# A change to a kernel

A Trainium2 kernel in raw Bass. Each change is traced through the code before it is run; then its result is given, and at the end why.

## The inputs

From the reference program:

~~~python
D_MODEL = 1024
BATCH = 1
SEQ = 256
DEPTH = 2
CHUNK = 64
N_META = 16
BLOCK = 128
N_MIXERS = 3
HEAD_DIM = 64
N_HEADS = D_MODEL // HEAD_DIM
N_KV_HEADS = 4
KV_GROUP = N_HEADS // N_KV_HEADS
KV_DIM = N_KV_HEADS * HEAD_DIM
WINDOW = 128
WINDOW_CHUNKS = WINDOW // CHUNK
ROPE_THETA = 10000.0
D_LRU = D_MODEL
LRU_BLOCK = 256
N_LRU_BLOCKS = D_LRU // LRU_BLOCK
CONV_WIDTH = 4
LRU_C = 8.0
D_FF = 2816
RMS_EPS = 1e-6
N_SB = len(range(0, DEPTH, N_MIXERS))
N_SWA = len(range(1, DEPTH, N_MIXERS))
N_LRU = len(range(2, DEPTH, N_MIXERS))
kernel_name = "hybrid_chunk_causal_sb_swa_rglru_macaron"
_drawn_inputs = setup_inputs
def setup_inputs(seed: int = 0) -> dict:
    key = jax.random.key(seed)
    ks = jax.random.split(key, 20)
    def nrm(k, shape, fan_in):
        return jax.random.normal(k, shape, jnp.float32) * fan_in ** -0.5
    u = jax.random.uniform(ks[18], (N_LRU, D_LRU), jnp.float32, minval=0.9, maxval=0.999)
    a_base = u ** (1.0 / LRU_C)
    lru_lambda = jnp.log(a_base) - jnp.log1p(-a_base)
    return {
        "x": jax.random.normal(ks[0], (BATCH, SEQ, D_MODEL), jnp.float32),
        "meta_tokens": jax.random.normal(ks[1], (N_META, D_MODEL), jnp.float32),
        "norm_g": 1.0 + 0.05 * jax.random.normal(ks[2], (DEPTH, 6, D_MODEL), jnp.float32),
        "ffn_w_gate": nrm(ks[3], (DEPTH, 2, D_MODEL, D_FF), D_MODEL),
        "ffn_w_up": nrm(ks[4], (DEPTH, 2, D_MODEL, D_FF), D_MODEL),
        "ffn_w_down": nrm(ks[5], (DEPTH, 2, D_FF, D_MODEL), D_FF),
        "sb_w_in": nrm(ks[6], (N_SB, D_MODEL, 3 * D_MODEL), D_MODEL),
        "sb_w_out": nrm(ks[7], (N_SB, D_MODEL, D_MODEL), D_MODEL),
        "swa_w_in": nrm(ks[8], (N_SWA, D_MODEL, D_MODEL + 2 * KV_DIM), D_MODEL),
        "swa_sinks": 0.5 * jax.random.normal(ks[9], (N_SWA, N_HEADS), jnp.float32),
        "swa_w_out": nrm(ks[10], (N_SWA, D_MODEL, D_MODEL), D_MODEL),
        "lru_w_in": nrm(ks[11], (N_LRU, D_MODEL, 2 * D_LRU), D_MODEL),
        "lru_conv_w": nrm(ks[12], (N_LRU, CONV_WIDTH, D_LRU), CONV_WIDTH),
        "lru_conv_b": 0.01 * jax.random.normal(ks[13], (N_LRU, D_LRU), jnp.float32),
        "lru_w_a": nrm(ks[14], (N_LRU, N_LRU_BLOCKS, LRU_BLOCK, LRU_BLOCK), LRU_BLOCK),
        "lru_b_a": 0.01 * jax.random.normal(ks[15], (N_LRU, D_LRU), jnp.float32),
        "lru_w_x": nrm(ks[16], (N_LRU, N_LRU_BLOCKS, LRU_BLOCK, LRU_BLOCK), LRU_BLOCK),
        "lru_b_x": 0.01 * jax.random.normal(ks[17], (N_LRU, D_LRU), jnp.float32),
        "lru_lambda": lru_lambda,
        "lru_w_out": nrm(ks[19], (N_LRU, D_LRU, D_MODEL), D_LRU),
    }
def setup_inputs(seed=0):
    import zlib
    import numpy as np
    out = dict(_drawn_inputs(seed))
    spreads = {}
    factors = {'swa_sinks': 8.0}
    for name, (base, spread) in spreads.items():
        noise = np.random.default_rng([zlib.crc32(name.encode()), seed]).standard_normal(out[name].shape)
        drawn = base * np.exp(spread * noise) if base else spread * noise
        out[name] = __import__('jax').numpy.asarray(drawn.astype(out[name].dtype))
    for name, factor in factors.items():
        out[name] = (out[name] * factor).astype(out[name].dtype)
    return out
~~~

## The kernel

This version passes the check below. Parts that the changes do not touch are left out, as marked.

~~~python
from contextlib import ExitStack
import numpy as np
import concourse.bass as bass
from concourse import mybir
P = 128
D = 1024
KT = D // P
SEQ = 256
META = 16
L = META + SEQ
DEPTH = 2
FF = 2816
HD = 64
NH = D // HD
NKV = 4
GROUP = NH // NKV
# ... lines 17 to 23 left out
SLOTS = 4
HALF = PW // 2
SB_KEY = [0, 128, L - P]
# ... lines 27 to 35 stand in the diff
               ("rot", P), ("cos", L), ("sin", L)):
    CONST[_n] = (_at, _at + _w)
    _at += _w
CONST_W = _at
FEW = 2 * P
# ... lines 41 to 47 left out
        self.u, self.kind, self.g0, self.n_in, self.n_out = u, kind, g0, n_in, n_out
# ... lines 49 to 55 left out
def plan():
    subs, g = [], 0
    for u, (kind, n_in, n_out) in enumerate([("ffn", 22, 11), ("sb", 12, 4), ("ffn", 22, 11),
                                             ("ffn", 22, 11), ("swa", 6, 4), ("ffn", 22, 11)]):
        subs.append(Sub(u, kind, g, n_in, n_out, META if u == 5 else 0, META if u >= 4 else 0))
        g += n_in + n_out
    return subs, g
SUBS, PANELS = plan()
# ... lines 64 to 69 stand in the diff
    ctx = ExitStack()
    with ctx:
        def sb(name, shape, dt=F32):
            return ctx.enter_context(nc.sbuf_tensor(name, shape, dt))
        def sem(name):
            return ctx.enter_context(nc.semaphore(name))
        ps = ctx.enter_context(nc.psum_tensor("ps", [P, 8, 512], F32))
        const = sb("const", [P, CONST_W])
# ... lines 78 to 81 left out
        y_hi = sb("y_hi", [P, KT, L], F32R)
        y_lo = sb("y_lo", [P, KT, L], F32R)
        fT = sb("fT", [P, KT, L])
        sq = sb("sq", [P, KT, L])
        gains = sb("gains", [P, DEPTH * 6 * KT])
        sinks = sb("sinks", [P, NH])
# ... lines 88 to 95 left out
        g_rows = sb("g_rows", [DEPTH * 6 * KT, P])
        s_row = sb("s_row", [1, NH])
# ... lines 98 to 104 left out
        with ExitStack() as over:
            def mix_sb(name, shape, dt=F32):
                return over.enter_context(nc.sbuf_tensor(name, shape, dt))
            qkv = mix_sb("qkv", [P, 3 * KT, L])
# ... lines 109 to 112 left out
            w = mix_sb("w", [P, 3, SB_W])
        with ExitStack() as over:
# ... lines 115 to 127 stand in the diff
            snk = swa_sb("snk", [P, 2, 2, GROUP])
            den = swa_sb("den", [P, 2, 2, GROUP])
            inv = swa_sb("inv", [P, 2, 2, GROUP])
        def cst(name, rows=P, a=0, b=None):
            lo, hi = CONST[name]
            return const[0:rows, lo + a:(hi if b is None else lo + b)]
        def spread(ap, n, t0):
            return ap[:, t0:L].unsqueeze(1).broadcast_to([P, n, L - t0])
        def x_rows(t):
            return t[:].rearrange("p a b -> p (a b)")[:, 0:2 * D].rearrange("p (a n) -> p a n", a=2)
        def meta_rows(t):
            return t[0:META].rearrange("p a b -> p (a b)")[:, 0:D]
        few_landed = sem("few_landed")
        const_in_sem = sem("const_landed")
        x_landed = sem("x_landed")
        small_landed = sem("small_landed")
# ... lines 144 to 147 left out
        small_T = sem("small_T")
        small_ready = sem("small_ready")
# ... lines 150 to 172 left out
        pre_var = sem("pre_var")
        pre_log = sem("pre_log")
# ... lines 175 to 180 stand in the diff
        z_ready = sem("z_ready")
        e_abs = sem("e_abs")
# ... lines 183 to 188 left out
        o_done = sem("o_done")
        oh_ready = sem("oh_ready")
        ol_ready = sem("ol_ready")
        rot_done = sem("rot_done")
        rs_ready = sem("rs_ready")
        rc_ready = sem("rc_ready")
        roped = sem("roped")
        s_done = sem("s_done")
        s_ready = sem("s_ready")
        top_ready = sem("top_ready")
        p_exp = sem("p_exp")
        stat = sem("stat")
        snk_sum = sem("snk_sum")
        snk_exp = sem("snk_exp")
        p_ready = sem("p_ready")
        pt_done = sem("pt_done")
        pt_saved = sem("pt_saved")
        pt16_saved = sem("pt16_saved")
# ... lines 207 to 211 left out
        drained_before = [sum(t.n_in for t in SUBS[:u] if t.kind != "ffn") for u in range(7)]
        def steps(eng, n, body):
            if n >= 8:
                with eng.Fori(0, n // 4) as it:
                    for i in range(4):
                        body(i, it)
                rest = range(n // 4 * 4, n)
            else:
                rest = range(n)
            for i in rest:
                body(i, 0)
# ... lines 223 to 226 left out
        def _(sp_eng):
            sp_eng.dma_start(x_rows(sq), x_in.rearrange("(a p) d -> p a d", p=P)).then_inc(x_landed, 16)
            def load(g, more, src):
                if g >= RAW_SLOTS:
                    sp_eng.wait_ge(lo_ready, 2 * (g - RAW_SLOTS + 1) + 2 * more)
                sp_eng.dma_start(raw[:, g % RAW_SLOTS, :].rearrange("p (k n) -> p k n", n=src.shape[-1]), src)\
                      .then_inc(raw_landed[g % RAW_SLOTS], 16)
            def columns(wt, i):
                return wt.rearrange("(k p) n -> p k n", p=P)[:, :, bass.ds(256 * i, 256)]
            def rows(wt, i):
                return wt.rearrange("(r c p) n -> p r c n", c=2, p=P)[:, bass.ds(i, 1)].rearrange(
                    "p r c n -> p (r c) n")
            def pairs(lo, n, body):
                with sp_eng.Fori(0, n // 2) as it:
                    for c in range(2):
                        body(lo + c, 2 * it, 2 * it + c)
                if n % 2:
                    body(lo + n - 1, 0, n - 1)
            for t in SUBS:
                if t.kind == "ffn":
# ... lines 247 to 252 stand in the diff
                            load(3, 2 * it - 2, columns(w_up[0, 0], it))
                    else:
                        with sp_eng.Fori(0, 11) as it:
                            load(t.g0, 2 * it, columns(w_gate[t.layer, j], it))
                            load(t.g0 + 1, 2 * it, columns(w_up[t.layer, j], it))
# ... lines 258 to 264 stand in the diff
                a, half = n // 2, n % 2
                if n % 2 == 0:
                    sp_eng.wait_ge(out_a, n // 2 + 1)
                else:
                    sp_eng.wait_ge(out_d, n // 2 + 1)
                sp_eng.dma_start(out_v[a, :, 512 * half:512 * half + 512],
                                 x_rows(sq)[:, a, 512 * half:512 * half + 512]).then_inc(out_stored, 16)
            sp_eng.wait_ge(out_stored, 64)
        @block.gpsimd
        def _(pool):
# ... lines 275 to 284 stand in the diff
                if g >= PANELS:
                    return
                a.wait_ge(raw_landed[g % RAW_SLOTS], 16 * (g // RAW_SLOTS + 1) + 32 * it)
                if g >= SLOTS:
                    a.wait_ge(panel_done, g - SLOTS + 1 + 4 * it)
                for c in range(2):
                    part = slice(c * HALF, (c + 1) * HALF)
                    nc.scalar.copy(w_hi[:, g % SLOTS, part], raw[:, g % RAW_SLOTS, part]).then_inc(hi_ready, 1)
            def split_y(b):
                t0 = SUBS[b].t_in
                for d in range(KT):
                    a.wait_ge(x_ready, KT * b + d + 1)
                    nc.scalar.activation(y_hi[:, d, t0:L], xT[:, d, t0:L], ACT.Copy,
                                         scale=gains[:, SUBS[b].pre + d:SUBS[b].pre + d + 1]).then_inc(yh_ready, 1)
# ... lines 299 to 304 stand in the diff
                    nc.scalar.activation(fT[:, 4 * c:4 * c + 4, t0:L], xT[:, 4 * c:4 * c + 4, t0:L],
                                         ACT.Square).then_inc(x_sq, 1)
                conv_hi(SUBS[b].g0 + 3)
                a.wait_ge(pre_var, b + 1)
                nc.scalar.activation(pre_ln[:, t0:L], pre_ms[:, t0:L], ACT.Ln).then_inc(pre_log, 1)
                a.wait_ge(pre_log, b + 1)
                nc.scalar.activation(rms_inv[:, t0:L], pre_ln[:, t0:L], ACT.Exp, scale=-0.5).then_inc(rms_ready, 1)
# ... lines 312 to 325 stand in the diff
                if t.kind == "ffn":
                    base = pairs_before[t.u]
# ... lines 328 to 339 left out
                elif t.kind == "sb":
# ... lines 341 to 344 left out
                    for st in range(NH + 5):
# ... lines 346 to 348 left out
                        if 3 <= st < NH + 3:
                            h = st - 3
                            a.wait_ge(d_ready, h + 1)
                            nc.scalar.activation(w[:, h % 3], w[:, h % 3], ACT.Exp).then_inc(w_ready, 1)
                        if st < NH:
                            a.wait_ge(e_exp, st + 1)
                            nc.scalar.activation(e[:, st % 2], e[:, st % 2], ACT.Ln, bias=1.0).then_inc(e_ln, 1)
                        if st >= 5 and (st - 5) % 2 == 1:
                            q = (st - 5) // 2
# ... lines 358 to 393 stand in the diff
                steps(a, n_split(t), lambda i, it: conv_hi(t.g_out + i + 4, it))
                k = t.u
                t0 = t.t_out
                for n in range(3):
                    a.wait_ge(f_done, KT * k + 2 * n + 2)
                    b0 = BANK_OUT[2 * n]
# ... lines 400 to 417 left out
        def _(v):
# ... lines 419 to 462 left out
            for t in SUBS:
                if t.kind == "ffn":
                    base = pairs_before[t.u]
                    t0 = t.t_in
                    def in_step(i, it):
                        j = i // 2
                        b0 = BANK_IN[i % 4][0]
# ... lines 470 to 474 left out
                        else:
# ... lines 476 to 482 left out
                                                    h_hi[:, bass.ds(2 * j + 4 * it, 2), t0:L].bitcast(F32),
                                                    ALU.subtract).then_inc(hl_ready, 1)
# ... lines 485 to 495 stand in the diff
                    v.wait_ge(const_in_sem, 16)
                    for st in range(NH + 6):
                        if st == 2:
                            for n in range(1, 6, 2):
                                v.wait_ge(v_turned, n + 1)
# ... lines 501 to 523 left out
                        if 3 <= st < NH + 3:
                            h = st - 3
                            v.wait_ge(c_done, h + 1)
                            if h >= 3:
                                v.wait_ge(o_done, h - 2)
                            nc.vector.tensor_tensor(w[:, h % 3], z[:, h % 4], ps[:, 2 + h % 2, 0:SB_W],
                                                    ALU.subtract).then_inc(d_ready, 1)
                        if st >= 6 and (st - 6) % 2 == 0 and (st - 6) // 2 < 8:
                            q = (st - 6) // 2
                            v.wait_ge(oh_ready, q + 1)
# ... lines 534 to 573 stand in the diff
                        nc.vector.tensor_tensor(top[:, q], top[:, q], sk, ALU.max).then_inc(stat, 1)
                        v.wait_ge(stat, 6 * gq + 3)
                        nc.vector.tensor_scalar(neg[:, q], top[:, q], -1.0, None, ALU.mult).then_inc(top_ready, 1)
                        v.wait_ge(top_ready, gq + 1)
                        nc.vector.tensor_tensor(snk[:, q], neg[:, q], sk, ALU.add).then_inc(snk_sum, 1)
                    def normalise(gq):
                        q = gq % 2
                        v.wait_ge(snk_exp, gq + 1)
                        v.wait_ge(p_exp, 8 * gq + 8)
                        nc.vector.tensor_tensor(den[:, q], tot[:, q], snk[:, q], ALU.add).then_inc(stat, 1)
                        v.wait_ge(stat, 6 * gq + 4)
                        nc.vector.reciprocal(inv[:, q], den[:, q]).then_inc(stat, 2)
                        v.wait_ge(stat, 6 * gq + 6)
# ... lines 587 to 618 stand in the diff
                v.wait_ge(f_sq, 5 * k + 2)
                nc.vector.tensor_tensor(sq[:, 0:2, t0:L], sq[:, 0:2, t0:L], sq[:, 2:4, t0:L],
                                        ALU.add).then_inc(f_acc, 1)
                v.wait_ge(f_acc, 2 * k + 1)
                nc.vector.tensor_tensor(sq[:, 0, t0:L], sq[:, 0, t0:L], sq[:, 1, t0:L], ALU.add).then_inc(f_acc, 1)
# ... lines 624 to 661 left out
        def _(pe):
            def three(dst, slot, col, yh, yl, first, last):
                pc = slice(col, col + P)
                nc.tensor.matmul(dst, w_lo[:, slot, pc], yh, start=first, stop=False)
# ... lines 666 to 678 stand in the diff
                                             x_rows(sq)[:, c, P * d:P * d + P], cst("ident"))
                mm.then_inc(x_turned, 1)
            for t in SUBS:
                t0 = t.t_in
                head = HEAD if t.u else 1
                for k in range(KT):
                    if k == KT - 1 and t.u:
                        pe.wait_ge(x_acc, 3 * t.u + 3)
                        nc.tensor.matmul(ps[:, BANK_PRE, t0:L], cst("ones"), fT[:, 0, t0:L],
                                         start=True, stop=True).then_inc(pre_sum, 1)
# ... lines 689 to 708 left out
                    else:
                        pe.wait_ge(yl_ready, KT * t.u + k + 1)
                        for i in range(head):
                            g = t.g0 + i
                            for c in range(2):
                                mm = three(ps[:, BANK_IN[i][c], t0:L], g % SLOTS, 256 * k + P * c,
                                           y_hi[:, k, t0:L], y_lo[:, k, t0:L], False, True)
                            mm.then_inc(panel_done, 1)
                def in_panel(i, it):
                    g = t.g0 + i
                    pe.wait_ge(lo_ready, 2 * g + 2 + 8 * it)
                    if i < 3:
                        pass
                    elif i == 3:
                        pe.wait_ge(pre_var, t.u + 1)
                    elif t.kind == "ffn":
                        done, n = (gate_ready, h_ready)[i % 2], pairs_before[t.u] + (i - 4) // 2 + 1
                        pe.wait_ge(done, n + 2 * it)
                    else:
                        pe.wait_ge(proj_drained, drained_before[t.u] + i - 3 + 4 * it)
                    for c in range(2):
                        for k in range(KT):
# ... lines 731 to 736 stand in the diff
                    pe.wait_ge(x_acc, 3)
# ... lines 738 to 744 stand in the diff
                        r = slice(HD * (h % 2), HD * (h % 2) + HD)
                        if h >= 2:
                            pe.wait_ge(z_ready, h - 1)
                        for n in range(3):
                            q0, k0 = SB_Q0[n], SB_KEY[n]
                            mm = nc.tensor.matmul(ps[:, h % 2, SB_COL[n]:SB_COL[n] + L - q0],
                                                  qkv[r, KT + h // 2, k0:k0 + P], qkv[r, h // 2, q0:L],
                                                  start=True, stop=True)
                        mm.then_inc(z_done, 1)
# ... lines 754 to 769 left out
                    def values(h):
                        pe.wait_ge(w_ready, h + 1)
                        q = h // 2
                        if h == 0:
                            pe.wait_ge(v_saved_a, 3)
                            pe.wait_ge(v_saved_d, 3)
                        if q >= 2:
                            pe.wait_ge(ol_ready, q - 1)
                        r = slice(HD * (h % 2), HD * (h % 2) + HD)
                        for n in range(3):
                            mm = nc.tensor.matmul(ps[r, 4 + q % 2, SB_Q0[n]:L], v_tok[:, n, HD * h:HD * h + HD],
                                                  w[:, h % 3, SB_COL[n]:SB_COL[n] + L - SB_Q0[n]],
                                                  start=(n == 0), stop=(n == 2), skip_group_check=True)
                        mm.then_inc(o_done, 1)
# ... lines 784 to 787 left out
                    for n in range(6):
                        for c in range(4):
                            mm = nc.tensor.transpose(
                                ps[:, 2 + n, P * c:P * c + P],
                                qkv[:, 2 * KT + 4 * (n % 2) + c, SB_KEY[n // 2]:SB_KEY[n // 2] + P], cst("ident"))
                        mm.then_inc(v_turned, 1)
                    for st in range(2, NH + 4):
                        if st < NH:
                            scores(st)
                        if 2 <= st < NH + 2:
                            running_sums(st - 2)
# ... lines 799 to 880 stand in the diff
                    g = t.g_out + i
# ... lines 882 to 886 left out
                    for d in range(KT):
                        if first and t.kind == "ffn" and d % 2 == 0:
                            pe.wait_ge((gate_ready, h_ready)[d // 2 % 2], pairs_before[t.u] + 10 + d // 4)
                        for c in range(2):
                            mm = three(ps[:, BANK_OUT[d], t0:L], g % SLOTS, D * c + P * d,
# ... lines 892 to 908 left out
                        mm = nc.tensor.matmul(ps[:, BANK_POST, t0:L], cst("ones"), sq[:, d, t0:L],
                                              start=(d == 0), stop=(d == 7))
# ... lines 911 to 926 left out
def constants():
# ... lines 928 to 932 left out
    for n in range(3):
        q = np.arange(SB_Q0[n], L)
        key = SB_KEY[n] + p
        seen = (key[:, None] < q[None, :]) & (key[:, None] >= (256 if n == 2 else 0))
        part("mask_sb")[:, SB_COL[n]:SB_COL[n] + len(q)] = np.where(seen, 0, HIDDEN)
    part("tri")[:] = p[:, None] >= p[None, :]
# ... lines 939 to 945 stand in the diff
        part("mask_sw")[:, SW_COL[n]:SW_COL[n] + len(key)] = np.where(seen, 0, HIDDEN)
    first = p % HD < HD // 2
# ... lines 948 to 972 left out
~~~

## The check

Each version is built for the chip and then run in the instruction-level simulator with its race detector on. The run must end, and the outputs must be finite and agree with the reference within bounds. A version can fail by a data race, a semaphore race, a deadlock, NaN or inf, wrong values, a read of memory that it has not written, or a refusal by the build. The simulator fills memory that was never written with NaN and refuses most reads of bytes that still belong to an earlier tile. The race detector takes semaphore waits and drains, with what follows from them, as order. Queue order serves between TensorE's matmuls and transposes, except in the row-tile case below; on another engine it does not order a compute instruction's write after an earlier compute instruction's read, whatever the distance. It also counts as data races, when nothing orders them, two engines on one PSUM bank and 32-partition quadrant, reads included; two matmuls from different row tiles of one tiling mode into one bank and quadrant; and two Pool instructions in which different Q7 cores both read or both write the same 16 partitions, the cores being counted from each operand's start partition. A wait on an engine's compute instruction covers its earlier compute instructions. Most reads of SBUF or PSUM bytes last written under another tensor's name are refused, padding included.

## Change 1, to the kernel above

~~~diff
--- before.py
+++ after.py
@@ -27,9 +27,14 @@
 SB_Q0 = [0, 128, 256]
 SB_COL = [0, 272, 416]
 SB_W = 432
-SW_KEYS = [144, 272]
+SW_TOKENS = [list(range(144)), list(range(META)) + list(range(80, L))]
+SW_RUNS = [(0, 0, 144), (144, 0, META), (160, 80, 192)]
+SW_KEYS = [len(t) for t in SW_TOKENS]
 SW_COL = [0, 144]
-SW_W = 416
+SW_W = 352
+SW_WIN = [(0, 0, 0), (0, 16, 112), (1, 0, 0), (1, 80, 48)]
+SWA_PANELS = [4, 0, 1, 2, 3, 5]
+SW_LAG = 7
 CONST = {}
 _at = 0
 for _n, _w in (("ident", P), ("ones", P), ("mask_sb", SB_W), ("tri", P), ("mask_sw", SW_W),
@@ -64,6 +69,9 @@
 BANK_IN = [(0, 1), (2, 3), (4, 5), (6, 7)]
 BANK_OUT = [4, 5, 6, 7, 0, 1, 2, 3]
 BANK_POST, BANK_PRE = 6, 7
+SW_BANK = [4, 5, 2, 3]
+ROT_BANK = [4, 6, 4, 6, 0]
+ROPE_AT = {0: 2, 4: 3, 8: 4}
 HEAD = 3
 def build(nc, x_in, meta_in, norm_g, w_gate, w_up, w_down, sb_w_in, sb_w_out,
           swa_w_in, swa_sinks, swa_w_out, const_in, out):
@@ -115,13 +123,13 @@
             def swa_sb(name, shape, dt=F32):
                 return over.enter_context(nc.sbuf_tensor(name, shape, dt))
             swa_sb("under_qkv", [P, 12, L])
-            kd = swa_sb("kd", [P, NKV, L])
-            vt = swa_sb("vt", [P, 3, NKV * HD])
-            rot_s = swa_sb("rot_s", [P, 2, 2, L])
-            rot_c = swa_sb("rot_c", [P, 2, 2, L])
-            s = swa_sb("s", [P, 2, GROUP, SW_W])
-            p_t = swa_sb("p_t", [P, 2, 384])
-            p_t16 = swa_sb("p_t16", [META, 2, 256])
+            kd = swa_sb("kd", [P, NKV, SW_W])
+            v_win = swa_sb("v_win", [P, 2, 4, P])
+            vt = swa_sb("vt", [P, 4, NKV * HD])
+            rot_s = swa_sb("rot_s", [P, 2, L])
+            rot_c = swa_sb("rot_c", [P, 2, L])
+            s = swa_sb("s", [P, 3, GROUP, SW_W])
+            p_t = swa_sb("p_t", [P, 2, 512])
             top = swa_sb("top", [P, 2, 2, GROUP])
             neg = swa_sb("neg", [P, 2, 2, GROUP])
             tot = swa_sb("tot", [P, 2, 2, GROUP])
@@ -175,6 +183,9 @@
         rms_ready = sem("rms_ready")
         proj_drained = sem("proj_drained")
         v_turned = sem("v_turned")
+        win_zero = sem("win_zero")
+        win_ready = sem("win_ready")
+        kd_ready = sem("kd_ready")
         v_saved_a = sem("v_saved_a")
         v_saved_d = sem("v_saved_d")
         z_done = sem("z_done")
@@ -247,6 +258,7 @@
                     j = t.part // 2
                     if t.u == 0:
                         load(0, 0, columns(w_gate[0, 0], 0))
+                        sp_eng.wait_ge(small_landed, 32)
                         load(1, 0, columns(w_up[0, 0], 0))
                         with sp_eng.Fori(1, 11) as it:
                             load(2, 2 * it - 2, columns(w_gate[0, 0], it))
@@ -258,7 +270,11 @@
                     pairs(t.g_out, 11, lambda g, more, i: load(g, more, rows(w_down[t.layer, j], i)))
                 else:
                     w_in, w_out = (sb_w_in[0], sb_w_out[0]) if t.kind == "sb" else (swa_w_in[0], swa_w_out[0])
-                    pairs(t.g0, t.n_in, lambda g, more, i: load(g, more, columns(w_in, i)))
+                    if t.kind == "sb":
+                        pairs(t.g0, t.n_in, lambda g, more, i: load(g, more, columns(w_in, i)))
+                    else:
+                        for i in range(t.n_in):
+                            load(t.g0 + i, 0, columns(w_in, SWA_PANELS[i]))
                     pairs(t.g_out, t.n_out, lambda g, more, i: load(g, more, rows(w_out, i)))
             out_v = out.rearrange("(a p) d -> a p d", p=P)
             for n in range(4):
@@ -275,10 +291,21 @@
             pool.wait_ge(const_in_sem, 16)
             for b in range(5):
                 pool.wait_ge(proj_drained, drained_before[4] + b + 1)
-                if b >= 2:
-                    pool.wait_ge(roped, b - 1)
-                nc.gpsimd.tensor_tensor(rot_c[:, b % 2], qkv[:, 2 * b:2 * b + 2, :],
+                if b == 0:
+                    nc.gpsimd.memset(v_win[:], 0.0).then_inc(win_zero, 1)
+                else:
+                    pool.wait_ge(roped, b)
+                nc.gpsimd.tensor_tensor(rot_c[:], qkv[:, 2 * b:2 * b + 2, :],
                                         spread(cst("cos"), 2, 0), ALU.mult).then_inc(rc_ready, 1)
+            pool.wait_ge(proj_drained, drained_before[4] + 6)
+            pool.wait_ge(win_zero, 1)
+            for n, (c, k0, zero) in enumerate(SW_WIN):
+                tokens = SW_TOKENS[c][k0 + zero:k0 + P]
+                cut = [i for i in range(len(tokens)) if i == 0 or tokens[i] != tokens[i - 1] + 1] + [len(tokens)]
+                for i0, i1 in zip(cut, cut[1:]):
+                    cp = nc.gpsimd.tensor_copy(v_win[:, :, n, zero + i0:zero + i1],
+                                               qkv[:, 10:12, tokens[i0]:tokens[i0] + i1 - i0])
+                cp.then_inc(win_ready, 1)
         @block.scalar
         def _(a):
             def conv_hi(g, it=0):
@@ -299,6 +326,7 @@
                     if b == 0 and d == 3:
                         conv_hi(0)
                 if b == 0:
+                    a.dma_start(const[:, FEW:CONST_W], const_in[:, FEW:CONST_W]).then_inc(const_in_sem, 16)
                     conv_hi(1)
                     conv_hi(2)
                 for c in range(2):
@@ -312,14 +340,13 @@
                 if SUBS[b].kind == "ffn":
                     nc.scalar.preload_act_table_set("silu_and_others")
             a.dma_start(const[:, 0:FEW], const_in[:, 0:FEW]).then_inc(few_landed, 16)
+            a.dma_start(meta_rows(fT), meta_in).then_inc(x_landed, 16)
             a.dma_start(g_rows[:], norm_g.rearrange("l n (k p) -> (l n k) p", p=P)).then_inc(small_landed, 16)
             a.dma_start(s_row[:], swa_sinks).then_inc(small_landed, 16)
-            a.dma_start(meta_rows(fT), meta_in).then_inc(x_landed, 16)
-            a.dma_start(const[:, FEW:CONST_W], const_in[:, FEW:CONST_W]).then_inc(const_in_sem, 16)
             nc.scalar.preload_act_table_set("natural_log_exp_and_others")
             a.wait_ge(small_T, 1)
-            nc.scalar.copy(gains[:], ps[:, 0, 288:288 + 96]).then_inc(small_ready, 1)
-            nc.scalar.copy(sinks[:], ps[:, 1, 288:288 + NH]).then_inc(small_ready, 1)
+            nc.scalar.copy(gains[:], ps[:, 7, 288:288 + 96]).then_inc(small_ready, 1)
+            nc.scalar.copy(sinks[:], ps[:, 7, 384:384 + NH]).then_inc(small_ready, 1)
             a.wait_ge(small_ready, 2)
             split_y(0)
             for t in SUBS:
@@ -358,36 +385,46 @@
                             a.wait_ge(o_done, 2 * q + 2)
                             nc.scalar.copy(y_hi[:, q, :], ps[:, 4 + q % 2, 0:L]).then_inc(oh_ready, 1)
                 else:
-                    steps(a, t.n_in, lambda i, it: conv_hi(t.g0 + i + 4, it))
-                    a.wait_ge(v_turned, 7)
-                    nc.scalar.copy(vt[:, 0:2, :], ps[:, 6, :].rearrange("p (a b) -> p a b", a=2)).then_inc(v_saved_a, 1)
-                    def exps(gq):
-                        a.wait_ge(top_ready, gq + 1)
-                        for h in range(GROUP):
-                            for c in range(2):
-                                k0, k1 = SW_COL[c], SW_COL[c] + SW_KEYS[c]
-                                nc.scalar.activation(s[:, gq % 2, h, k0:k1], s[:, gq % 2, h, k0:k1], ACT.Exp,
-                                                     bias=neg[:, gq % 2, c, h:h + 1],
-                                                     accum_out=tot[:, gq % 2, c, h:h + 1]).then_inc(p_exp, 1)
-                        a.wait_ge(snk_sum, gq + 1)
-                        nc.scalar.activation(snk[:, gq % 2], snk[:, gq % 2], ACT.Exp).then_inc(snk_exp, 1)
-                    def save_pt(h):
-                        a.wait_ge(pt_done, h + 1)
-                        if h >= 2:
-                            a.wait_ge(o_done, NH + h - 1)
-                        nc.scalar.copy(p_t[:, h % 2], ps[:, 4 + h % 2, 0:384]).then_inc(pt_saved, 1)
+                    for i in range(t.n_in):
+                        conv_hi(t.g0 + i + 4)
+                        if i == 2:
+                            a.wait_ge(roped, 1)
+                            for half in range(2):
+                                r = slice(HD * half, HD * half + HD)
+                                for to in range(2):
+                                    for at, tok, n in SW_RUNS:
+                                        nc.scalar.copy(kd[HD * to:HD * to + HD, half:NKV:2, at:at + n],
+                                                       qkv[r, 0:2, tok:tok + n]).then_inc(kd_ready, 1)
+                    for n in range(2):
+                        a.wait_ge(v_turned, 6 + n + 1)
+                        nc.scalar.copy(vt[:, 2 * n:2 * n + 2, :],
+                                       ps[:, 2 + n, :].rearrange("p (a b) -> p a b", a=2)).then_inc(v_saved_a, 1)
+                    def exps(h):
+                        gq, q = h // GROUP, h // GROUP % 2
+                        for c in range(2):
+                            k0, k1 = SW_COL[c], SW_COL[c] + SW_KEYS[c]
+                            nc.scalar.activation(s[:, gq % 3, h % GROUP, k0:k1], s[:, gq % 3, h % GROUP, k0:k1],
+                                                 ACT.Exp, bias=neg[:, q, c, h % GROUP:h % GROUP + 1],
+                                                 accum_out=tot[:, q, c, h % GROUP:h % GROUP + 1]).then_inc(p_exp, 1)
                     def save_o(q):
                         a.wait_ge(o_done, NH + 2 * q + 2)
-                        nc.scalar.copy(y_hi[:, q, META:L], ps[:, 2 + q % 2, 0:256])\
-                            .then_inc(oh_ready, 1)
-                    exps(0)
-                    for gq in range(NKV):
-                        if gq + 1 < NKV:
-                            exps(gq + 1)
-                        for h in range(GROUP * gq, GROUP * gq + GROUP):
-                            save_pt(h)
-                            if h % 2 == 0 and h >= 2:
-                                save_o(h // 2 - 1)
+                        nc.scalar.copy(y_hi[:, q, META:L], ps[:, 6 + q % 2, 0:256]).then_inc(oh_ready, 1)
+                    for st in range(NH + SW_LAG + 3):
+                        h = st - SW_LAG
+                        if 0 <= h < NH:
+                            a.wait_ge(pt_done, h + 1)
+                            if h >= 2:
+                                a.wait_ge(o_done, NH + h - 1)
+                            nc.scalar.copy(p_t[:, h % 2], ps[:, 4 + h % 2, :]).then_inc(pt_saved, 1)
+                        gq = st // GROUP - 1
+                        if 0 <= gq < NKV and st % GROUP < 2:
+                            if st % GROUP == 0:
+                                a.wait_ge(snk_sum, gq + 1)
+                                nc.scalar.activation(snk[:, gq % 2], snk[:, gq % 2], ACT.Exp).then_inc(snk_exp, 1)
+                            exps(GROUP * gq + 2 * (st % GROUP))
+                            exps(GROUP * gq + 2 * (st % GROUP) + 1)
+                        if h >= 3 and (h - 3) % 2 == 0 and (h - 3) // 2 < NH // 2:
+                            save_o((h - 3) // 2)
                     save_o(NH // 2 - 1)
                 if t.kind == "ffn":
                     nc.scalar.preload_act_table_set("natural_log_exp_and_others")
@@ -485,11 +522,26 @@
                             v.wait_ge(hl_ready, base + j + 1 + 2 * it)
                     steps(v, 22, in_step)
                 else:
+                    def rope(b):
+                        b0 = ROT_BANK[b]
+                        v.wait_ge(rot_done, b + 1)
+                        nc.vector.tensor_tensor(rot_s[:], ps[:, b0:b0 + 2, 0:L], spread(cst("sin"), 2, 0),
+                                                ALU.mult).then_inc(rs_ready, 1)
+                        v.wait_ge(rs_ready, b + 1)
+                        v.wait_ge(rc_ready, b + 1)
+                        nc.vector.tensor_tensor(qkv[:, 2 * b:2 * b + 2, :], rot_s[:], rot_c[:],
+                                                ALU.add).then_inc(roped, 1)
+                        v.wait_ge(roped, b + 1)
                     def drain(i, it):
                         b0 = BANK_IN[i % 4][0]
                         v.wait_ge(panel_done, t.g0 + i + 1 + 4 * it)
                         nc.vector.tensor_tensor(qkv[:, bass.ds(2 * i + 8 * it, 2), :], ps[:, b0:b0 + 2, 0:L],
                                                 spread(rms_inv, 2, 0), ALU.mult).then_inc(proj_drained, 1)
+                        if t.kind == "swa" and i == 3:
+                            v.wait_ge(const_in_sem, 16)
+                            rope(0)
+                        if t.kind == "swa" and i == 4:
+                            rope(1)
                         conv_lo(t.g0 + i + 4, it)
                     steps(v, t.n_in, drain)
                 if t.kind == "sb":
@@ -534,40 +586,20 @@
                             nc.vector.tensor_tensor(y_lo[:, q, :], ps[:, 4 + q % 2, 0:L],
                                                     y_hi[:, q, :].bitcast(F32), ALU.subtract).then_inc(ol_ready, 1)
                 elif t.kind == "swa":
-                    for b in range(5):
-                        b0 = BANK_IN[b % 4][0]
-                        v.wait_ge(rot_done, b + 1)
-                        if b >= 2:
-                            v.wait_ge(roped, b - 1)
-                        nc.vector.tensor_tensor(rot_s[:, b % 2], ps[:, b0:b0 + 2, 0:L], spread(cst("sin"), 2, 0),
-                                                ALU.mult).then_inc(rs_ready, 1)
-                        v.wait_ge(rs_ready, b + 1)
-                        v.wait_ge(rc_ready, b + 1)
-                        if b < 4:
-                            nc.vector.tensor_tensor(qkv[:, 2 * b:2 * b + 2, :], rot_s[:, b % 2], rot_c[:, b % 2],
-                                                    ALU.add).then_inc(roped, 1)
-                        else:
-                            for kv in range(NKV):
-                                r = slice(HD * (kv % 2), HD * (kv % 2) + HD)
-                                for to in range(2):
-                                    nc.vector.tensor_tensor(kd[HD * to:HD * to + HD, kv, :],
-                                                            rot_s[r, b % 2, kv // 2, :],
-                                                            rot_c[r, b % 2, kv // 2, :], ALU.add).then_inc(roped, 1)
-                    v.wait_ge(v_turned, 8)
-                    nc.vector.tensor_copy(vt[0:META, 2, :], ps[0:META, 5, 0:NKV * HD]).then_inc(v_saved_d, 1)
+                    v.wait_ge(const_in_sem, 16)
                     def mask_scores(h):
                         gq = h // GROUP
                         v.wait_ge(s_done, h + 1)
-                        if gq >= 2:
-                            v.wait_ge(pt_done, h - 2 * GROUP + 1)
-                        nc.vector.scalar_tensor_tensor(out=s[:, gq % 2, h % GROUP], in0=ps[:, h % 2, 0:SW_W],
+                        if gq >= 3:
+                            v.wait_ge(pt_done, GROUP * (gq - 2))
+                        nc.vector.scalar_tensor_tensor(out=s[:, gq % 3, h % GROUP], in0=ps[:, SW_BANK[h % 4], 0:SW_W],
                                                        scalar=SCALE, in1=cst("mask_sw"), op0=ALU.mult,
                                                        op1=ALU.add).then_inc(s_ready, 1)
                     def maxima(gq):
                         q = gq % 2
                         v.wait_ge(s_ready, GROUP * gq + GROUP)
                         for c in range(2):
-                            nc.vector.tensor_reduce(top[:, q, c, :], s[:, q, :, SW_COL[c]:SW_COL[c] + SW_KEYS[c]],
+                            nc.vector.tensor_reduce(top[:, q, c, :], s[:, gq % 3, :, SW_COL[c]:SW_COL[c] + SW_KEYS[c]],
                                                     AX.X, ALU.max).then_inc(stat, 1)
                         v.wait_ge(stat, 6 * gq + 2)
                         sk = sinks[:, GROUP * gq:GROUP * gq + GROUP].unsqueeze(1).broadcast_to([P, 2, GROUP])
@@ -587,32 +619,24 @@
                         for h in range(GROUP):
                             for c in range(2):
                                 k0, k1 = SW_COL[c], SW_COL[c] + SW_KEYS[c]
-                                nc.vector.tensor_scalar(s[:, q, h, k0:k1], s[:, q, h, k0:k1],
+                                nc.vector.tensor_scalar(s[:, gq % 3, h, k0:k1], s[:, gq % 3, h, k0:k1],
                                                         inv[:, q, c, h:h + 1], None, ALU.mult).then_inc(p_ready, 1)
-                    def save_pt16(h):
-                        v.wait_ge(pt_done, h + 1)
-                        if h >= 2:
-                            v.wait_ge(o_done, NH + h - 1)
-                        nc.vector.tensor_copy(p_t16[:, h % 2], ps[0:META, 6 + h % 2, 0:256])\
-                            .then_inc(pt16_saved, 1)
                     def save_o(q):
                         v.wait_ge(oh_ready, 8 + q + 1)
-                        nc.vector.tensor_tensor(y_lo[:, q, META:L], ps[:, 2 + q % 2, 0:256],
+                        nc.vector.tensor_tensor(y_lo[:, q, META:L], ps[:, 6 + q % 2, 0:256],
                                                 y_hi[:, q, META:L].bitcast(F32), ALU.subtract).then_inc(ol_ready, 1)
-                    for h in range(GROUP):
-                        mask_scores(h)
-                    maxima(0)
-                    for gq in range(NKV):
-                        if gq + 1 < NKV:
-                            for h in range(GROUP * gq + GROUP, GROUP * gq + 2 * GROUP):
-                                mask_scores(h)
-                        normalise(gq)
-                        if gq + 1 < NKV:
-                            maxima(gq + 1)
-                        for h in range(GROUP * gq, GROUP * gq + GROUP):
-                            save_pt16(h)
-                            if h % 2 == 0 and h >= 2:
-                                save_o(h // 2 - 1)
+                    for st in range(NH + SW_LAG + 3):
+                        if st in ROPE_AT:
+                            rope(ROPE_AT[st])
+                        if st < NH:
+                            mask_scores(st)
+                        if st < NH and st % GROUP == GROUP - 1:
+                            maxima(st // GROUP)
+                        if st % GROUP == 2 and 1 <= st // GROUP <= NKV:
+                            normalise(st // GROUP - 1)
+                        h = st - SW_LAG
+                        if h >= 3 and (h - 3) % 2 == 0 and (h - 3) // 2 < NH // 2:
+                            save_o((h - 3) // 2)
                     save_o(NH // 2 - 1)
                 steps(v, n_split(t), lambda i, it: conv_lo(t.g_out + i + 4, it))
                 k, t0 = t.u, t.t_out
@@ -666,13 +690,15 @@
                 nc.tensor.matmul(dst, w_hi[:, slot, pc], yh, start=False, stop=False)
                 return nc.tensor.matmul(dst, w_hi[:, slot, pc], yl, start=False, stop=last)
             pe.wait_ge(few_landed, 16)
-            pe.wait_ge(small_landed, 32)
-            nc.tensor.transpose(ps[:, 0, 288:288 + 96], g_rows[:], cst("ident", 96, 0, 96))
-            nc.tensor.matmul(ps[:, 1, 288:288 + NH], cst("ones", 1), s_row[:], start=True, stop=True)\
-                .then_inc(small_T, 1)
             pe.wait_ge(x_landed, 32)
-            pe.wait_ge(small_ready, 2)
             for d in range(KT):
+                if d == 2:
+                    pe.wait_ge(small_landed, 32)
+                    nc.tensor.transpose(ps[:, 7, 288:288 + 96], g_rows[:], cst("ident", 96, 0, 96))
+                    nc.tensor.matmul(ps[:, 7, 384:384 + NH], cst("ones", 1), s_row[:], start=True, stop=True)\
+                        .then_inc(small_T, 1)
+                if d == 7:
+                    pe.wait_ge(small_ready, 2)
                 nc.tensor.transpose(ps[:, d, 0:META], meta_rows(fT)[:, P * d:P * d + P], cst("ident", META, 0, META))
                 for c in range(2):
                     mm = nc.tensor.transpose(ps[:, d, META + P * c:META + P * c + P],
@@ -731,6 +757,16 @@
                             mm = three(ps[:, BANK_IN[i % 4][c], t0:L], g % SLOTS, 256 * k + P * c,
                                        y_hi[:, k, t0:L], y_lo[:, k, t0:L], k == 0, k == KT - 1)
                     mm.then_inc(panel_done, 1)
+                def rotate(b):
+                    if b == 0:
+                        pe.wait_ge(const_in_sem, 16)
+                    pe.wait_ge(proj_drained, drained_before[4] + (3, 4, 4, 4, 5)[b])
+                    if b in (2, 3):
+                        pe.wait_ge(rs_ready, b - 1)
+                    for c in range(2):
+                        mm = nc.tensor.matmul(ps[:, ROT_BANK[b] + c, 0:L], cst("rot"), qkv[:, 2 * b + c, :],
+                                              start=True, stop=True)
+                    mm.then_inc(rot_done, 1)
                 for i in range(head, 3):
                     in_panel(i, 0)
                 if t.u == 0:
@@ -738,7 +774,13 @@
                     nc.tensor.matmul(ps[:, BANK_PRE, t0:L], cst("ones"), fT[:, 0, t0:L],
                                      start=True, stop=True).then_inc(pre_sum, 1)
                 in_panel(3, 0)
-                steps(pe, t.n_in - 4, lambda i, it: in_panel(i + 4, it))
+                if t.kind == "swa":
+                    rotate(0)
+                    in_panel(4, 0)
+                    rotate(1)
+                    in_panel(5, 0)
+                else:
+                    steps(pe, t.n_in - 4, lambda i, it: in_panel(i + 4, it))
                 if t.kind == "sb":
                     qd = drained_before[t.u]
                     def scores(h):
@@ -799,82 +841,60 @@
                         if 4 <= st:
                             values(st - 4)
                 elif t.kind == "swa":
-                    qd = drained_before[t.u]
-                    for b in range(5):
-                        if b == 0:
-                            pe.wait_ge(proj_drained, qd + 5)
-                        if b == 1:
-                            pe.wait_ge(proj_drained, qd + 6)
-                        if b == 4:
-                            pe.wait_ge(rs_ready, 1)
-                        for c in range(2):
-                            mm = nc.tensor.matmul(ps[:, BANK_IN[b % 4][c], 0:L], cst("rot"), qkv[:, 2 * b + c, :],
-                                                  start=True, stop=True)
-                        mm.then_inc(rot_done, 1)
-                    pe.wait_ge(rs_ready, 4)
-                    for n in range(3):
-                        rows = META if n == 2 else P
-                        for c in range(2):
-                            dst = ps[0:rows, 5, P * c:P * c + P] if n == 2 else \
-                                ps[:, 6, 256 * n + P * c:256 * n + P * c + P]
-                            mm = nc.tensor.transpose(dst, qkv[:, 10 + c, P * n:P * n + rows], cst("ident"))
-                        if n:
-                            mm.then_inc(v_turned, 1)
                     def scores(h):
                         r = slice(HD * (h % 2), HD * (h % 2) + HD)
                         kv = h // GROUP
-                        if h >= 2:
-                            pe.wait_ge(s_ready, h - 1)
+                        if h % 4 == 0:
+                            pe.wait_ge(roped, 2 + h // 4)
+                            pe.wait_ge(kd_ready, 12)
+                        if h >= 4:
+                            pe.wait_ge(s_ready, h - 3)
                         for c in range(2):
-                            mm = nc.tensor.matmul(ps[:, h % 2, SW_COL[c]:SW_COL[c] + SW_KEYS[c]],
-                                                  qkv[r, h // 2, META + P * c:META + P * c + P],
-                                                  kd[r, kv, 0:SW_KEYS[c]], start=True, stop=True)
+                            mm = nc.tensor.matmul(ps[:, SW_BANK[h % 4], SW_COL[c]:SW_COL[c] + SW_KEYS[c]],
+                                                  qkv[r, 2 + h // 2, META + P * c:META + P * c + P],
+                                                  kd[r, kv, SW_COL[c]:SW_COL[c] + SW_KEYS[c]], start=True, stop=True)
                         mm.then_inc(s_done, 1)
                     def turn(h):
-                        pr = s[:, (h // GROUP) % 2, h % GROUP]
+                        pr = s[:, h // GROUP % 3, h % GROUP]
                         pe.wait_ge(p_ready, 2 * h + 2)
                         if h >= 2:
                             pe.wait_ge(pt_saved, h - 1)
-                            pe.wait_ge(pt16_saved, h - 1)
-                        b = 4 + h % 2
-                        c1 = SW_COL[1]
-                        nc.tensor.transpose(ps[:, b, 0:P], pr[:, 0:P], cst("ident"))
-                        nc.tensor.transpose(ps[:, b, P:2 * P], pr[:, c1:c1 + P], cst("ident"))
-                        nc.tensor.transpose(ps[:, b, 2 * P:3 * P], pr[:, c1 + P:c1 + 2 * P], cst("ident"))
-                        nc.tensor.transpose(ps[0:META, 6 + h % 2, 0:P], pr[:, P:P + META], cst("ident"))
-                        nc.tensor.transpose(ps[0:META, 6 + h % 2, P:2 * P], pr[:, c1 + 2 * P:c1 + 2 * P + META],
-                                            cst("ident")).then_inc(pt_done, 1)
+                        for n, (c, k0, _) in enumerate(SW_WIN):
+                            mm = nc.tensor.transpose(ps[:, 4 + h % 2, P * n:P * n + P],
+                                                     pr[:, SW_COL[c] + k0:SW_COL[c] + k0 + P], cst("ident"))
+                        mm.then_inc(pt_done, 1)
                     def values(h):
                         q = h // 2
                         r = slice(HD * (h % 2), HD * (h % 2) + HD)
                         vc = slice(HD * (h // GROUP), HD * (h // GROUP) + HD)
                         pe.wait_ge(pt_saved, h + 1)
-                        pe.wait_ge(pt16_saved, h + 1)
                         if q >= 2:
                             pe.wait_ge(ol_ready, 8 + q - 1)
-                        big, small = p_t[:, h % 2], p_t16[:, h % 2]
-                        mv = nc.tensor.matmul
-                        d0, d1 = ps[r, 2 + q % 2, 0:P], ps[r, 2 + q % 2, P:2 * P]
-                        mv(d0, vt[:, 0, vc], big[:, 0:P], start=True, stop=False)
-                        mv(d0, vt[0:META, 1, vc], small[:, 0:P], start=False, stop=True)
-                        mv(d1, vt[:, 0, vc], big[:, P:2 * P], start=True, stop=False)
-                        mv(d1, vt[:, 1, vc], big[:, 2 * P:3 * P], start=False, stop=False)
-                        mv(d1, vt[0:META, 2, vc], small[:, P:2 * P], start=False, stop=True).then_inc(o_done, 1)
-                    pe.wait_ge(roped, 4 + 8)
-                    pe.wait_ge(rs_ready, 5)
-                    for h in range(GROUP):
-                        scores(h)
-                    pe.wait_ge(v_saved_a, 4)
-                    pe.wait_ge(v_saved_d, 4)
-                    for gq in range(NKV):
-                        if gq + 1 < NKV:
-                            for h in range(GROUP * gq + GROUP, GROUP * gq + 2 * GROUP):
-                                scores(h)
-                        for h in range(GROUP * gq, GROUP * gq + GROUP):
-                            turn(h)
-                            if h:
-                                values(h - 1)
-                    values(NH - 1)
+                        for n, (c, _, zero) in enumerate(SW_WIN):
+                            mm = nc.tensor.matmul(ps[r, 6 + q % 2, P * c:P * c + P], vt[:, n, vc],
+                                                  p_t[:, h % 2, P * n:P * n + P], start=(zero == 0),
+                                                  stop=(zero > 0))
+                        mm.then_inc(o_done, 1)
+                    rotate(2)
+                    rotate(3)
+                    rotate(4)
+                    pe.wait_ge(win_ready, 4)
+                    pe.wait_ge(proj_drained, drained_before[4] + 6)
+                    for n in range(4):
+                        for c in range(2):
+                            mm = nc.tensor.transpose(ps[:, 2 + n // 2, 256 * (n % 2) + P * c:256 * (n % 2) + P * c + P],
+                                                     v_win[:, c, n, :], cst("ident"))
+                        if n % 2:
+                            mm.then_inc(v_turned, 1)
+                    for st in range(NH + SW_LAG + 1):
+                        if st == 2:
+                            pe.wait_ge(v_saved_a, 5)
+                        if st < NH:
+                            scores(st)
+                        if 0 <= st - SW_LAG < NH:
+                            turn(st - SW_LAG)
+                        if st - SW_LAG >= 1:
+                            values(st - SW_LAG - 1)
                 t0 = t.t_out
                 src_hi, src_lo = (h_hi, h_lo) if t.kind == "ffn" else (y_hi, y_lo)
                 def out_panel(i, it, first=False, last=False):
@@ -939,7 +959,7 @@
     part("ident")[:] = np.eye(P)
     part("ones")[:] = 1
     for n in range(2):
-        key = np.arange(SW_KEYS[n])
+        key = np.array(SW_TOKENS[n])
         key_chunk = np.where(key < META, -1, (key - META) // CHUNK)
         own = (2 * n + p // CHUNK)[:, None]
         seen = (key_chunk == -1) | ((key_chunk >= own - 1) & (key_chunk <= own))
~~~

### Trace

1. The diff, in order.
   - Constants: `SW_TOKENS`, `SW_RUNS`, `SW_W` 352, `SW_WIN`, `SWA_PANELS`, `SW_LAG` 7, `SW_BANK`, `ROT_BANK` = [4,6,4,6,0], `ROPE_AT` = {0:2, 4:3, 8:4}.
   - SBUF: `kd` widened, `v_win` new, `vt` now 4 windows, single `rot_s`/`rot_c`, `s` with 3 slots, `p_t` 512 wide, `p_t16` gone.
   - Semaphores: `win_zero`, `win_ready`, `kd_ready`.
   - SP: a wait on `small_landed` before load 1; swa panels permuted.
   - Pool: memset of `v_win`, one `rot_c`, then window copies.
   - ACT: DMA order, gains and sinks read from bank 7, `kd` copies, a staged loop.
   - DVE: `rope` inside the drains and inside the stage loop, `mask_scores` on four banks.
   - PE: small transposes at d == 2 in bank 7, `rotate`, window transposes, a staged loop.
   - Constants builder: the keys are `SW_TOKENS`.

2. Token arithmetic. The second list is 16 + (272-80) = 208 tokens, so 144 + 208 = 352 = `SW_W`. `SW_RUNS` covers 0:144, 144:160 and 160:352, so `kd` is written in full. The four windows are tokens 0..127 of list 0; 16..143 of list 0 with the first 112 rows zero; positions 0..127 of list 1; positions 80..207 of list 1 with the first 48 zero. Fresh keys are 128 + 16 = 144 and 128 + 80 = 208. Consistent.

3. Space. The overlay is 3264 + 1408 + 1024 + 1024 + 544 + 544 + 4224 + 1024 plus 96 small words = 13152 words. The sb overlay's visible part is `qkv` 6528 and `w` 1296; its other tensors are in left-out lines. The swa growth is about 1150 words, and the total cannot be formed from printed lines.

4. Start-up. Does moving gains and sinks into bank 7 collide? PE writes 288:384 and 384:400, then `small_T`. ACT reads bank 7 while PE transposes into banks 2 to 6, and `if d == 7: pe.wait_ge(small_ready, 2)` holds the next bank 7 write. The second matmul's start clears only written-bits over the bank, not data, as the Trainium skill's PSUM page says. Both matmuls start at partition 0, so their row tiles do not differ within one mode. ACT's wait on `small_T` needs only DMAs and two transposes; no cycle.

5. Constant DMA. It is issued later on ACT, at b == 0. Pool waits on `const_in_sem`, DVE waits before sb and swa use, and `rotate(0)` waits 16. The first panels use only `ident` and `ones`, inside `FEW` = 256 columns. No early reader is visible.

6. Projection banks in swa, with qd = `drained_before[4]`. Panels 0..3 use bank pairs 0/1, 2/3, 4/5, 6/7. `rotate(0)` waits qd+3, so banks 4/5 are drained. `in_panel(4)` waits qd+1 for 0/1. `rotate(1)` waits qd+4 for 6/7. `in_panel(5)` waits qd+2 for 2/3. `rotate(2)` waits `rs_ready` 1, `rotate(3)` waits `rs_ready` 2, and `rotate(4)` waits qd+5 for banks 0/1. Every reused bank has its reader's increment in front.

7. Could the drain section stall? DVE drains 0, 1, 2, with conv_lo for g0+4..6, whose high halves ACT copies at i = 0, 1, 2. ACT then waits `roped` 1. DVE drains 3 and enters `rope(0)`: PE supplies `rot_done` 1, Pool supplies `rc_ready` 1 after qd+1. `roped` becomes 1 and ACT makes 2·2·3 = 12 `kd` copies, then conv_hi(g0+7). DVE's conv_lo(g0+7) follows. `rope(1)` after drain 4 needs `rot_done` 2 (PE, after panel 4) and `rc_ready` 2 (Pool, `roped` 1). It sets `roped` = 2. Panel 5 then runs and drain 5 gives qd+6. This part moves.

8. Rope buffers. `rope` ends with `v.wait_ge(roped, b + 1)`, which orders the next `rot_s` write after the add; Pool's `pool.wait_ge(roped, b)` orders `rot_c` likewise. The in-place `qkv` write follows `rot_done` and `rc_ready`, the two readers' increments.

9. The Pool program from there. The b loop holds all five `rot_c` products, and the window copies stand after it:
   - b = 2 waits `roped` 2: met, `rc_ready` 3.
   - b = 3 waits `roped` 3.
   - b = 4 waits `roped` 4.
   - only then `pool.wait_ge(proj_drained, drained_before[4] + 6)` and the copies that raise `win_ready` to 4.
   So `win_ready` reaches 4 only after `roped` reaches 4, that is, after `rope(3)`.

10. Where is `rope(3)`? In DVE's stage loop, `if st in ROPE_AT: rope(ROPE_AT[st])`:
   - st = 0: `rope(2)` has `rot_done` 3 and `rc_ready` 3, so `roped` = 3. Next `mask_scores(0)` executes `v.wait_ge(s_done, 1)`.
   - `rope(3)` comes at st = 4, behind `mask_scores(0)` to `mask_scores(3)`, thus behind `s_done` 4.

11. Who raises `s_done`? Only swa's `scores(h)` on PE. Its program runs rotate(2), rotate(3), rotate(4), then `pe.wait_ge(win_ready, 4)`, the window transposes, and then the stage loop with `scores(0)`. PE therefore stands at `win_ready` 0 with no score issued.

12. Can another party break it? Pool at b = 4 sees `roped` = 3 and needs 4. DVE sees `s_done` = 0 and needs 1. PE sees `win_ready` = 0 and needs 4. `win_ready` is raised only by the copies after the b loop, and `roped` only by `rope`. ACT waits at `v_turned` 7, downstream of PE. The cycle PE → Pool → DVE → PE is closed in program order, on every schedule; each wait is a sequencer wait in that engine's single stream.

13. Remaining places, briefly. The memset and the copies into `v_win` are joined by `win_zero` and no PSUM operand appears on Pool. `scores(h)` at h ≥ 4 waits `s_ready` h-3, matching its four banks. Head 0's `roped` 2 is satisfied and `kd_ready` 12 too. `SW_BANK` 4/5 at scores shares with `turn`'s banks 4/5: `turn(h)` writes bank 4 + h%2 at stage h+7, in a PE stream that also places scores there, but execution never arrives.

14. Weighing. No race was found in the lines reached before swa's stage loop. The first failure met is the three-engine wait cycle, certain rather than possible: the forecast is that the kernel stops after `rope(2)`, with Pool on `roped`, DVE on `s_done` and PE on `win_ready`.

Verdict before the run: it deadlocks (chance of passing: 2 in 100).

### Result

The version deadlocked.

~~~text
DeadlockException: Deadlock detected!
simulate(): machine quiescent with 28 timeline(s) still parked — deadlock:
  core 0 I-1238: parked on SemWait { wait: SyncWait { sync_type: semaphore, id: 138, ant_name: Some("v_turned"), wait_mode: sem_ge_imm, wait_value: Some(7), wait_reg: None }, receive_overhead_ns: 8 }
  core 0 I-2732: parked on SemWait { wait: SyncWait { sync_type: semaphore, id: 160, ant_name: Some("s_done"), wait_mode: sem_ge_imm, wait_value: Some(1), wait_reg: None }, receive_overhead_ns: 7 }
[cut]
~~~

## Trying a fix

Steps 9 to 12 of the trace found this fault: `v_turned` 7 and `s_done` 1 are its downstream and DVE waits. The repair here raises `win_ready` before Pool needs a `roped` count behind `s_done`. Bank reuse and the repeated final `save_o`, hidden behind it, are mended too.

~~~diff
--- before.py
+++ after.py
@@ -70,7 +70,7 @@
 BANK_OUT = [4, 5, 6, 7, 0, 1, 2, 3]
 BANK_POST, BANK_PRE = 6, 7
-SW_BANK = [4, 5, 2, 3]
-ROT_BANK = [4, 6, 4, 6, 0]
-ROPE_AT = {0: 2, 4: 3, 8: 4}
+SW_BANK = [0, 1, 2, 3]
+ROT_BANK = [4, 6, 4, 6, 4]
+ROPE_AT = {0: 2, 4: 3, 6: 4}
 HEAD = 3
 def build(nc, x_in, meta_in, norm_g, w_gate, w_up, w_down, sb_w_in, sb_w_out,
@@ -298,13 +298,15 @@
                 nc.gpsimd.tensor_tensor(rot_c[:], qkv[:, 2 * b:2 * b + 2, :],
                                         spread(cst("cos"), 2, 0), ALU.mult).then_inc(rc_ready, 1)
-            pool.wait_ge(proj_drained, drained_before[4] + 6)
-            pool.wait_ge(win_zero, 1)
-            for n, (c, k0, zero) in enumerate(SW_WIN):
-                tokens = SW_TOKENS[c][k0 + zero:k0 + P]
-                cut = [i for i in range(len(tokens)) if i == 0 or tokens[i] != tokens[i - 1] + 1] + [len(tokens)]
-                for i0, i1 in zip(cut, cut[1:]):
-                    cp = nc.gpsimd.tensor_copy(v_win[:, :, n, zero + i0:zero + i1],
-                                               qkv[:, 10:12, tokens[i0]:tokens[i0] + i1 - i0])
-                cp.then_inc(win_ready, 1)
+                if b == 2:
+                    pool.wait_ge(proj_drained, drained_before[4] + 6)
+                    pool.wait_ge(win_zero, 1)
+                    for n, (c, k0, zero) in enumerate(SW_WIN):
+                        tokens = SW_TOKENS[c][k0 + zero:k0 + P]
+                        cut = [i for i in range(len(tokens)) if i == 0 or tokens[i] != tokens[i - 1] + 1]
+                        cut = cut + [len(tokens)]
+                        for i0, i1 in zip(cut, cut[1:]):
+                            cp = nc.gpsimd.tensor_copy(v_win[:, :, n, zero + i0:zero + i1],
+                                                       qkv[:, 10:12, tokens[i0]:tokens[i0] + i1 - i0])
+                        cp.then_inc(win_ready, 1)
         @block.scalar
         def _(a):
@@ -426,5 +428,4 @@
                         if h >= 3 and (h - 3) % 2 == 0 and (h - 3) // 2 < NH // 2:
                             save_o((h - 3) // 2)
-                    save_o(NH // 2 - 1)
                 if t.kind == "ffn":
                     nc.scalar.preload_act_table_set("natural_log_exp_and_others")
@@ -638,5 +639,4 @@
                         if h >= 3 and (h - 3) % 2 == 0 and (h - 3) // 2 < NH // 2:
                             save_o((h - 3) // 2)
-                    save_o(NH // 2 - 1)
                 steps(v, n_split(t), lambda i, it: conv_lo(t.g_out + i + 4, it))
                 k, t0 = t.u, t.t_out
@@ -762,5 +762,5 @@
                         pe.wait_ge(const_in_sem, 16)
                     pe.wait_ge(proj_drained, drained_before[4] + (3, 4, 4, 4, 5)[b])
-                    if b in (2, 3):
+                    if b in (2, 3, 4):
                         pe.wait_ge(rs_ready, b - 1)
                     for c in range(2):
~~~

Pool now copies the windows after `rc_ready` 3, needing only `roped` 2 and the sixth drain, so PE reaches `scores(0)`. Scores keep banks 0 to 3, away from `turn`; `rotate(4)` waits `rs_ready` 3, and `rope(4)` at stage 6 precedes `normalise(0)`, hence `turn(0)`. Stage 24 already runs `save_o(7)`, so eight increments remain per sub-layer. No tensor grows. The left-out output-panel waits, which must cover banks 6 and 7, are the main risk. Chance of passing: 80 in 100.

The patched version passed the check.

The patched version, not run on a chip, passed: the patch cures the cycle. The run tested its hunks only together, so it proves neither the bank change nor the dropped `save_o` calls needed. PE now waits for `rs_ready` 3 before `rotate(4)`, an overlap given up. "needing only `roped` 2 and the sixth drain" omits `win_zero` 1, which Pool's own memset raises. The panel-wait risk cannot be judged from the printed code, for it rests on left-out lines; the run passed with them unchanged.

## Why change 1 failed

The rule, from the code's waits, is that no increment may stand behind a wait that depends on it. Before the change DVE ran all five rotations ahead of any `mask_scores`, and Pool copied no windows. A chip would hang too: the Trainium skill's page on debugging hangs names an unsatisfiable set of semaphore waits as a cause (not run).

The trace in hindsight. Steps 9 to 12 decided it; the result bears out their cycle. Step 4 is false where it says "needs only DMAs and two transposes". Before `small_T` PE issues six transposes for d 0 and 1, one of `g_rows`, and a matmul.

Step 13 left banks 4/5 open. `scores(8)` waits for `s_ready` 5 and writes bank 4 with no wait for `pt_saved` 1, though ACT may still be reading `turn(0)` there: a hidden race, not run. The patched version keeps scores in banks 0 to 3, off the banks of `turn`.

Not named in the trace: the loops already reach `save_o(7)` at st 24, so the trailing `save_o(NH // 2 - 1)` repeats it, and ACT may rewrite `y_hi` while DVE reads it, a race also not run. The patched version drops both trailing calls. The space doubt of step 3 did not stop the build.

To carry over. When work moves onto another engine's queue or stages are interleaved, list for each engine what stands in front of each increment, and follow the waits around until they end or close a cycle.
